# A change to a kernel

A Trainium2 kernel in Tile for eight cores. Each change is traced through the code before it is run; then its result is given, and at the end why.

## The inputs

From the reference program:

~~~python
D_MODEL = 1024
BATCH = 1
SEQ = 512
DEPTH = 1
HEAD_DIM = 64
N_HEADS_SB = 8
N_HEADS_FOX = 8
D_SB = N_HEADS_SB * HEAD_DIM
D_FOX = N_HEADS_FOX * HEAD_DIM
D_MIX = D_SB + D_FOX
D_IN = 3 * D_SB + 3 * D_FOX + N_HEADS_FOX
D_FF = 2816
D_PLE = 256
BLOCK_Q = 128
EPS = 1e-6
FFN_RES_WEIGHT = 0.5
FORGET_BIAS_INIT = 3.0
kernel_name = "hybrid_stickbreak_fox_macaron_block"
_drawn_inputs = setup_float32
def setup_float32(seed: int = 0) -> dict:
    key = jax.random.key(0)
    ks = iter(jax.random.split(key, 32))
    def dense(shape, fan_in):
        return jax.random.normal(next(ks), (DEPTH,) + shape, jnp.float32) * (fan_in ** -0.5)
    def gain(dim):
        return 1.0 + 0.02 * jax.random.normal(next(ks), (DEPTH, dim), jnp.float32)
    inp = {}
    inp["x"] = jax.random.normal(next(ks), (BATCH, SEQ, D_MODEL), jnp.float32)
    inp["p"] = jax.random.normal(next(ks), (DEPTH, BATCH, SEQ, D_PLE), jnp.float32)
    inp["ffn1_pre_g"] = gain(D_MODEL)
    inp["ffn1_w_gate"] = dense((D_MODEL, D_FF), D_MODEL)
    inp["ffn1_w_up"] = dense((D_MODEL, D_FF), D_MODEL)
    inp["ffn1_w_down"] = dense((D_FF, D_MODEL), D_FF)
    inp["ffn1_post_g"] = gain(D_MODEL)
    inp["mix_pre_g"] = gain(D_MODEL)
    inp["w_in"] = dense((D_MODEL, D_IN), D_MODEL)
    inp["b_forget"] = FORGET_BIAS_INIT + 0.5 * jax.random.normal(next(ks), (DEPTH, N_HEADS_FOX), jnp.float32)
    inp["sb_group_g"] = gain(D_SB)
    inp["fox_group_g"] = gain(D_FOX)
    inp["w_out"] = dense((D_MIX, D_MODEL), D_MIX)
    inp["mix_post_g"] = gain(D_MODEL)
    inp["ffn2_pre_g"] = gain(D_MODEL)
    inp["ffn2_w_gate"] = dense((D_MODEL, D_FF), D_MODEL)
    inp["ffn2_w_up"] = dense((D_MODEL, D_FF), D_MODEL)
    inp["ffn2_w_down"] = dense((D_FF, D_MODEL), D_FF)
    inp["ffn2_post_g"] = gain(D_MODEL)
    inp["ple_pre_g"] = gain(D_MODEL)
    inp["w_ple_gate"] = dense((D_MODEL, D_MODEL), D_MODEL)
    inp["w_ple_proj"] = dense((D_PLE, D_MODEL), D_PLE)
    inp["ple_post_g"] = gain(D_MODEL)
    return inp
def setup_float32(seed=0):
    import zlib
    import numpy as np
    out = dict(_drawn_inputs(seed))
    spreads = {}
    factors = {'ffn1_pre_g': 3.938,
     'ffn1_post_g': 5.565,
     'mix_pre_g': 3.333,
     'sb_group_g': 23.919,
     'fox_group_g': 24.442,
     'mix_post_g': 12.32,
     'ffn2_pre_g': 24.019,
     'ffn2_post_g': 37.685,
     'ple_pre_g': 33.9,
     'ple_post_g': 24.111}
    for name, (base, spread) in spreads.items():
        noise = np.random.default_rng([zlib.crc32(name.encode()), seed]).standard_normal(out[name].shape)
        drawn = base * np.exp(spread * noise) if base else spread * noise
        out[name] = __import__('jax').numpy.asarray(drawn.astype(out[name].dtype))
    for name, factor in factors.items():
        out[name] = (out[name] * factor).astype(out[name].dtype)
    return out
def setup_inputs():
    return {k: jnp.asarray(v).astype(jnp.bfloat16) for k, v in setup_float32(0).items()}
~~~

## The kernel

This version passes the check below. Parts that the changes do not touch are left out, as marked.

~~~python
# ... lines 1 to 5 stand in the diff
F16 = mybir.dt.float16
F32 = mybir.dt.float32
EPS = 1e-6
ACT_SCALE = 2.0 ** -6
NEG = -1.0e30
AGC = ((0, 1), (1, 4), (4, 8))
RSC = ((0, 2), (2, 5), (5, 7), (7, 8))
LN_SET = "natural_log_exp_and_others"
def input_shard_spec():
    a = ("core_a", "core_b", "hbm")
    spec = {
        "p": (None, None, a, None),
# ... lines 18 to 24 left out
class Kernel:
    def __init__(self, tc, ins, outs, pool, pp):
        self.tc, self.nc, self.ins, self.out = tc, tc.nc, ins, outs[0]
        self.pool, self.pp = pool, pp
        self.n = 0
    def sb(self, shape, dt, name, tag=None):
        return self.pool.tile(shape, dt, name=name, tag=tag or name)
    def after(self, later, earlier):
        self.tc.add_manual_dep(
            later.ins,
            earlier.ins.name,
            mybir.DependencyInfo(mybir.DependencyClass.Sync, mybir.DependencyReason.DATA),
            reason="load order",
        )
    def mm(self, out, lhsT, rhs, start, stop, share=False):
        return self.nc.tensor.matmul(out, lhsT, rhs, start=start, stop=stop, skip_group_check=share)
    def buffers(self):
        sb = self.sb
        self.B = [self.pp.tile([128, 512], F32, name=f"bank{i}") for i in range(8)]
        self.rs = {}
        self.ag = {}
        for n in (1, 2):
            self.rs[n] = [sb([128, 8, b - a, 64], F16, f"rsin{n}_{a}") for a, b in RSC]
            self.ag[n] = [sb([128, b - a, 8, 64], F16, f"agin{n}_{a}") for a, b in AGC]
        self.oin = sb([128, 8, 64], F16, "oin")
        self.fin = sb([128, 8, 512], BF, "fin")
    def shared(self):
        t = self.rs[1] + self.ag[1] + [self.oin] + self.ag[2] + self.rs[2] + [self.fin]
        return [x[:] for x in t]
    def consts(self):
        nc, sb = self.nc, self.sb
        g = nc.gpsimd
        self.identb = sb([128, 128], BF, "identb")
        self.ident = sb([128, 128], F16, "ident")
        self.onesb = sb([128, 128], BF, "onesb")
# ... lines 60 to 62 left out
        self.un = sb([128, 128], F16, "un")
        self.negones = sb([128, 128], F16, "negones")
# ... lines 65 to 68 left out
        self.one32 = sb([1, 1], F32, "one32")
        nc.vector.memset(self.one32[:], 1.0)
        v = nc.vector
        v.memset(self.eps[:], EPS)
        v.memset(self.epss[:], EPS * ACT_SCALE * ACT_SCALE)
        self.wrm = sb([128, 512], BF, "wrm")
        self.twosb = sb([128, 128], BF, "twosb")
        v.memset(self.onesb[:], 1.0)
        v.memset(self.wrm[:], 0.0)
        v.memset(self.ident[:], 1.0)
        v.memset(self.twosb[:], 2.0)
        def sel(t, base, mult, step, op, fill, n=128):
            g.affine_select(out=t, in_=t, pattern=[[step, n]], compare_op=op, fill=fill, base=base, channel_multiplier=mult)
        sel(self.ident[:], 0, 1, -1, ALU.is_equal, 0.0)
        v.tensor_copy(self.identb[:], self.ident[:])
    def consts_late(self):
        nc = self.nc
        g, v = nc.gpsimd, nc.vector
        def sel(t, base, mult, step, op, fill, n=128):
            g.affine_select(out=t, in_=t, pattern=[[step, n]], compare_op=op, fill=fill, base=base, channel_multiplier=mult)
        g.memset(self.un[:], -1.0)
        sel(self.un[:], 0, 1, -1, ALU.is_ge, 0.0)
        g.memset(self.negones[:], -1.0)
        g.memset(self.masksb[:], 0.0)
        sel(self.masksb[:], 0, -1, 1, ALU.is_gt, NEG)
        g.memset(self.maskfx[:], 0.0)
        sel(self.maskfx[:], 0, 1, -1, ALU.is_ge, NEG)
        g.memset(self.tri[:], 1.0)
        sel(self.tri[:], 0, -1, 1, ALU.is_ge, 0.0, 512)
# ... lines 98 to 103 stand in the diff
    def load_first(self):
        nc, sb, ins = self.nc, self.sb, self.ins
        x = ins["x"]
        self.x = [sb([128, 1024], BF, f"x{i}", f"early{i}") for i in range(4)]
        self.gpre = sb([8, 128], BF, "gpre")
        self.wg, self.wu, self.wd = {}, {}, {}
        def ldx(i, h=None, eng=None):
            c = slice(0, 1024) if h is None else slice(h * 512, h * 512 + 512)
            (eng or nc.sync).dma_start(out=self.x[i][:, c], in_=x[0, i * 128:(i + 1) * 128, c])
# ... lines 113 to 121 stand in the diff
            self.load_gu(1, j)
    def alloc_ffn(self, n):
        self.wg[n] = [self.sb([128, 2, 352], BF, f"wg{n}_{j}", f"wg{j}") for j in range(4)]
        self.wu[n] = [self.sb([128, 2, 352], BF, f"wu{n}_{j}", f"wu{j}") for j in range(4)]
        self.wd[n] = self.sb([128, 3, 1024], BF, f"wd{n}", "wd")
    def load_gu(self, n, j):
        nc = self.nc
        r = slice(j * 256, (j + 1) * 256)
        a = nc.sync.dma_start(out=self.wg[n][j][:], in_=self.ins[f"ffn{n}_w_gate"][0, r, :].rearrange("(k p) f -> p k f", p=128))
        nc.sync.dma_start(out=self.wu[n][j][:], in_=self.ins[f"ffn{n}_w_up"][0, r, :].rearrange("(k p) f -> p k f", p=128))
        return a
    def load_down(self, n):
        nc = self.nc
        w = self.ins[f"ffn{n}_w_down"]
# ... lines 136 to 138 left out
    def load_small(self):
        nc, sb, ins = self.nc, self.sb, self.ins
        names = ["ffn1_post_g", "mix_pre_g", "mix_post_g", "ffn2_pre_g", "ffn2_post_g", "ple_pre_g"]
        self.gv = sb([56, 128], BF, "gv")
        for i, n in enumerate(names):
            nc.sync.dma_start(out=self.gv[i * 8:(i + 1) * 8, :], in_=ins[n][0, :].rearrange("(k p) -> k p", p=128))
        nc.sync.dma_start(out=self.gv[48:56, 0:64], in_=ins["sb_group_g"][0, :].rearrange("(k p) -> k p", p=64))
        nc.sync.dma_start(out=self.gv[48:56, 64:128], in_=ins["fox_group_g"][0, :].rearrange("(k p) -> k p", p=64))
        self.bfg = sb([128, 1], BF, "bfg")
        nc.sync.dma_start(out=self.bfg[:], in_=ins["b_forget"][0:1, 0:1].to_broadcast([128, 1]))
        self.xo = sb([64, 1024], BF, "xo")
        self.pid = nc.sync.partition_id()
        nc.sync.dma_start(out=self.xo[:], in_=ins["x"][0, bass.ds(self.pid * 64, 64), :])
    def load_win(self):
        nc, sb, ins = self.nc, self.sb, self.ins
        self.wq = sb([128, 8, 384], BF, "wq")
        self.wf = sb([128, 8, 1], BF, "wf")
        w = ins["w_in"]
        for s, b in enumerate((0, 3, 1, 4, 2, 5)):
            nc.sync.dma_start(
                out=self.wq[:, :, s * 64:(s + 1) * 64],
                in_=w[0, :, bass.ds(self.pid * 64 + b * 512, 64)].rearrange("(k p) f -> p k f", p=128),
            )
        nc.sync.dma_start(out=self.wf[:], in_=w[0, :, bass.ds(self.pid + 3072, 1)].rearrange("(k p) f -> p k f", p=128))
    def load_wout(self, gate):
        nc = self.nc
        self.wo = self.sb([128, 8, 1024], BF, "wo")
        w = self.ins["w_out"]
        for h in range(2):
            for s in range(0, 8, 4):
                r = slice(h * 512 + s * 64, h * 512 + (s + 4) * 64)
# ... lines 170 to 172 left out
                if h == 0 and s == 0:
                    self.after(d, gate)
    def load_ple(self, gate):
        nc, sb, ins = self.nc, self.sb, self.ins
        self.prow = sb([64, 256], BF, "prow")
        d = nc.sync.dma_start(out=self.prow[:], in_=ins["p"][0, 0, :, :])
        self.after(d, gate)
        self.wpp = sb([128, 2, 1024], BF, "wpp")
        nc.sync.dma_start(out=self.wpp[:], in_=ins["w_ple_proj"][0].rearrange("(k p) f -> p k f", p=128))
        self.gpo = sb([128, 512], BF, "gpo")
        for h in range(2):
            nc.sync.dma_start(
# ... lines 185 to 197 stand in the diff
        t = self.sb([128, ss.shape[1]], F32, f"ln{self.n}")
        nc.scalar.activation(t[:], ss, AF.Ln, bias=eps[:, 0:1], scale=scale)
        return nc.scalar.activation(out, t[:], AF.Exp, scale=-0.5)
    def warm(self, n, bank, cols=512):
        for _ in range(n):
            self.mm(self.B[bank][:, 0:cols], self.onesb[:], self.wrm[:, 0:cols], True, True)
    def prenorm_x(self):
        nc, B = self.nc, self.B
        self.hT = [self.sb([128, 8, 256], F16, f"hT{h}") for h in range(2)]
        self.gp = self.sb([128, 8], F32, "gp")
        self.xst = {}
        self.dg = [self.sb([128, 128], F16, f"dgx{i}") for i in range(4)]
    def stat_x(self, i):
# ... lines 211 to 216 left out
        nc.vector.tensor_tensor_reduce(
            out=j[:, 512:1024], in0=self.x[i][:, 512:1024], in1=self.x[i][:, 512:1024], scale=1.0 / 1024, scalar=EPS,
            op0=ALU.mult, op1=ALU.add, accum_out=b[:],
        )
        self.xst[i] = (a, b, r)
    def dg_x(self, tiles):
        nc = self.nc
        t = {i: self.sb([128, 1], F32, f"lnx{i}") for i in tiles}
        for i in tiles:
            a, b, r = self.xst[i]
            nc.scalar.activation(t[i][:], a[:], AF.Ln, bias=b[:, 0:1], scale=1.0 / 1024)
        for i in tiles:
            r = self.xst[i][2]
            nc.scalar.activation(r[:], t[i][:], AF.Exp, scale=-0.5)
        for i in tiles:
            nc.vector.tensor_scalar_mul(self.dg[i][:], self.ident[:], self.xst[i][2][:])
    def trans_x(self, half, kp, bank):
        st = self.B[bank]
        for i in range(2):
            for kk in range(2):
                k, c = kp * 2 + kk, kk * 256 + i * 128
                t = half * 2 + i
                self.mm(st[:, c:c + 128], self.x[t][:, k * 128:(k + 1) * 128], self.dg[t][:], True, True)
    def evac_x(self, half, kp, bank, eng):
        nc, st = self.nc, self.B[bank]
        k = kp * 2
        if eng is nc.scalar:
            for kk in range(2):
                nc.scalar.activation(
                    self.hT[half][:, k + kk, :], st[:, kk * 256:kk * 256 + 256], AF.Copy, scale=self.gp[:, k + kk:k + kk + 1]
                )
        else:
            for kk in range(2):
                nc.vector.tensor_scalar_mul(
                    self.hT[half][:, k + kk, :], st[:, kk * 256:kk * 256 + 256], self.gp[:, k + kk:k + kk + 1]
                )
    MS = ((0, 128), (128, 128), (256, 96))
    def gu(self, n, half, ks, rhs, ms=(0, 1, 2)):
        c = slice(half * 256, half * 256 + 256) if half is not None else slice(0, 512)
        for k in ks:
            for m in ms:
                o, w = self.MS[m]
                for t, bank in ((self.wg, m), (self.wu, 3 + m)):
                    self.mm(
                        self.B[bank][:w, c], t[n][k // 2][:, k % 2, o:o + w], rhs(k),
                        (k == 0) and half in (None, 0), k == 7, share=True,
                    )
    def silu(self, n, m):
        nc, B = self.nc, self.B
        o, w = self.MS[m]
        s = self.sb([128, 512], F16, f"silu{n}_{m}", f"silu{m}")
        nc.scalar.activation(s[:w, :], B[m][:w, :], AF.Silu)
        nc.vector.scalar_tensor_tensor(
            out=self.act[n][m][:w, :], in0=B[3 + m][:w, :], scalar=ACT_SCALE, in1=s[:w, :], op0=ALU.mult, op1=ALU.mult
        )
    DB = (6, 7, 0, 3, 1, 4, 2, 5)
    def down(self, n, cc, sem0):
        nc, B = self.nc, self.B
        def step(d, m):
            o, w = self.MS[m]
            self.mm(B[self.DB[d]][:], self.wd[n][:w, m, d * 128:(d + 1) * 128], self.act[n][m][:w, :], m == 0, m == 2)
# ... lines 278 to 281 left out
        for d in range(8):
            for m in range(2 if d < 6 else 0, 3):
                step(d, m)
            a, b = RSC[c]
            if d == a:
                sd = self.sb([128, 8, b - a, 64], F16, f"rsout{n}_{c}", f"rsout{c}")
            src = B[self.DB[d]][:].rearrange("p (s t) -> p s t", s=8)
            if d % 2 == 1:
                nc.scalar.copy(sd[:, :, d - a, :], src)
            else:
                nc.vector.tensor_copy(sd[:, :, d - a, :], src)
            if d == b - 1:
                k = cc.remote_dma_broadcast_einops(
                    self.rs[n][c][:], sd[:], remote_sem=cc.sems[sem0 + c], rearrange="R p S d t -> S p R d t"
                )
                cc.wait_inc(cc.sems[sem0 + c], k, acquire=[self.rs[n][c][:]])
                c += 1
    def chain_begin(self, tag, sf, st, gpost, gpp, gsq, xy):
        sb = self.sb
        return dict(
            tag=tag, sf=sf, st=st, gpost=gpost, gpp=gpp, gsq=gsq, xy=xy, first=True,
            u=sb([128, 8, 64], F16, f"u{tag}"),
            ug=sb([128, 8, 64], F16, f"ug{tag}"),
            sq=sb([128, 8, 64], BF, f"sq{tag}"),
            xu=sb([128, 8, 64], BF, f"xu{tag}"),
        )
    def chain_chunk(self, ch, f, k0, k1):
        nc = self.nc
        k = slice(k0, k1)
        n = k1 - k0
        f = f.rearrange("p (k t) -> p k t", k=n)
        def g(t):
            return t[:, k].unsqueeze(2).to_broadcast([128, n, 64])
# ... lines 315 to 333 stand in the diff
        r = sb([128, 64], F16, f"r{tag}")
        self.rstd(r[:], ch["sf"][:, 0:64], 1.0 / 1024, eps)
        q = [sb([128, 64], F32, f"q{tag}{i}") for i in range(4)]
        w = sb([128, 8, 64], F16, f"w{tag}")
        def wr(a, b):
            v.tensor_mul(w[:, a:b, :], ch["ug"][:, a:b, :], r[:].unsqueeze(1).to_broadcast([128, b - a, 64]))
        v.tensor_mul(q[0][:], st[:, 64:128], r[:])
        wr(0, 1)
        v.tensor_add(q[1][:], q[0][:], st[:, 128:192])
        wr(1, 2)
        v.tensor_mul(q[2][:], q[1][:], r[:])
        wr(2, 4)
        v.tensor_add(q[3][:], q[2][:], s0[:])
        r1 = sb([128, 64], F16, f"rn{tag}")
        self.rstd(r1[:], q[3][:], 1.0 / 1024, self.eps)
        wr(4, 8)
        v.tensor_add(w[:, 0:4, :], w[:, 0:4, :], xg[:, 0:4, :])
        v.tensor_add(w[:, 4:8, :], w[:, 4:8, :], xg[:, 4:8, :])
        h = sb([128, 8, 64], F16, f"h{tag}")
        for i, (a, b) in enumerate(AGC):
# ... lines 354 to 375 stand in the diff
        for R in range(8):
            self.mm(self.B[bank][:, 0:w], self.ident[:], self.rs[n][c][:, R, :, :], R == 0, R == 7)
        return self.B[bank][:, 0:w]
    def gather(self, cc, n, i, src, sem):
        k = cc.remote_dma_broadcast_einops(self.ag[n][i][:], src, remote_sem=cc.sems[sem], repeat="R p k t -> S p k R t")
        cc.wait_inc(cc.sems[sem], k, acquire=[self.ag[n][i][:]])
    def hk(self, n, k):
        for i, (a, b) in enumerate(AGC):
            if a <= k < b:
                return self.ag[n][i][:, k - a, :, :].rearrange("p r t -> p (r t)")
    def qkv(self):
        nc, B, sb = self.nc, self.B, self.sb
        def qk(k):
            h = self.hk(1, k)
            self.mm(B[0][:], self.wq[:, k, 0:128], h, k == 0, k == 7)
            self.mm(B[1][:], self.wq[:, k, 128:256], h, k == 0, k == 7)
        def vf(k):
            h = self.hk(1, k)
            for i in range(4):
                bank, o = B[2 + i // 2], (i % 2) * 129
                first = k == 0 and i % 2 == 0
                self.mm(bank[:, o:o + 128], h[:, i * 128:(i + 1) * 128], self.wq[:, k, 256:384], first, k == 7, share=True)
                self.mm(bank[:, o + 128:o + 129], h[:, i * 128:(i + 1) * 128], self.wf[:, k, :], False, k == 7, share=True)
# ... lines 399 to 405 left out
        self.q = sb([128, 512], F16, "q")
        self.k = sb([128, 512], F16, "k")
        self.v = sb([128, 4, 128], F16, "v")
# ... lines 409 to 411 left out
        for i in range(2):
            fv = B[2 + i][:, 0:258].rearrange("p (i c) -> p i c", i=2)
            nc.scalar.activation(spf[:, 2 * i:2 * i + 2], fv[:, :, 128], AF.Softplus, bias=self.negb[:], scale=-1.0)
# ... lines 415 to 422 left out
    def attention(self):
        nc, B, sb = self.nc, self.B, self.sb
        q, k, v = self.q, self.k, self.v
        z = [B[4][:, 0:512], B[5][:, 0:384], B[6][:, 0:256], B[6][:, 256:384]]
        for j in (2, 3, 1, 0):
            self.mm(z[j], k[0:64, j * 128:(j + 1) * 128], q[0:64, j * 128:512], j != 3, False, share=True)
            self.mm(z[j][:, 0:128], self.identb[:], self.masksb[:], False, False, share=True)
        sp = [sb([128, 512 - j * 128], F16, f"sp{j}") for j in range(4)]
        for j in (3, 2, 1, 0):
            nc.scalar.activation(sp[j][:], z[j], AF.Softplus)
        nc.scalar.preload_act_table_set(LN_SET)
        L = [B[2][:, 256:384], B[2][:, 0:256], B[1][:, 0:384], B[0][:, 0:512]]
        for n, (hi, i) in enumerate([(t, i) for i in range(4) for t in self.fhl]):
# ... lines 436 to 444 stand in the diff
            nl[i] = sb([128, w], F32, f"nl{i}")
            nm[i] = sb([128, 1], F32, f"nm{i}")
# ... lines 447 to 465 stand in the diff
        def norm(i):
# ... lines 467 to 473 stand in the diff
            src = L[i].rearrange("p (j c) -> p j c", c=128)
            dst = PT[:, 0:i + 1, i * 128:(i + 1) * 128]
            if eng is nc.scalar:
                nc.scalar.copy(dst, src)
            else:
                nc.vector.tensor_copy(dst, src)
        def pv(i):
            for j in range(i + 1):
                self.mm(ofx[:, i * 128:(i + 1) * 128], v[:, j, 64:128], PT[:, j, i * 128:(i + 1) * 128], j == 0, j == i)
        norm(3)
        norm(2)
# ... lines 485 to 500 stand in the diff
        nc, B, sb = self.nc, self.B, self.sb
        ss = B[7][:, 0:64]
        sq = sb([128, 8, 64], BF, "sqo")
        w = sb([128, 8, 64], F16, "wo_")
        nc.scalar.activation(sq[:, 0:4, :], self.oin[:, 0:4, :], AF.Square)
        nc.vector.tensor_mul(sq[:, 4:8, :], self.oin[:, 4:8, :], self.oin[:, 4:8, :])
        for kk in range(8):
            self.mm(ss, self.blkb[:], sq[:, kk, :], kk == 0, kk == 7)
        nc.vector.tensor_mul(w[:], self.oin[:], self.gg.unsqueeze(2).to_broadcast([128, 8, 64]))
        r = sb([128, 64], F16, "ro")
        self.rstd(r[:], ss, 1.0 / 512, self.eps)
        mg = sb([128, 8, 64], F16, "mg")
        for h in range(2):
            k = slice(h * 4, h * 4 + 4)
            nc.vector.tensor_mul(mg[:, k, :], w[:, k, :], r[:].unsqueeze(1).to_broadcast([128, 4, 64]))
        self.mg = mg
    def mix_out(self, c, bank):
        m = self.B[bank][:, 0:128]
        for dd in range(2):
            d = c * 2 + dd
            for s in range(8):
                self.mm(
                    m[:, dd * 64:dd * 64 + 64], self.wo[:, s, d * 128:(d + 1) * 128], self.mg[:, s, :],
                    s == 0 and dd == 0, s == 7, share=True,
                )
        return m
    def run(self, cc):
        nc, B, sb = self.nc, self.B, self.sb
        A, V = nc.scalar, nc.vector
        self.act = {n: [sb([128, 512], F16, f"act{n}_{m}", f"act{m}") for m in range(3)] for n in (1, 2)}
        self.load_first()
        nc.scalar.preload_act_table_set(LN_SET)
        self.consts()
        self.prenorm_x()
# ... lines 535 to 548 stand in the diff
        self.evac_x(0, 2, 2, A)
        self.evac_x(0, 3, 5, V)
        self.stat_x(3)
        self.dg_x((2, 3))
        nc.scalar.preload_act_table(AF.Silu)
        self.consts_late()
        def hA(k):
            return self.hT[0][:, k, :]
# ... lines 557 to 563 stand in the diff
        self.gu(1, 0, (4, 5), hA)
        for kp in (2, 3):
            self.trans_x(1, kp, stage[kp][0])
            self.evac_x(1, kp, *stage[kp])
        self.gu(1, 0, (6, 7), hA)
        self.gu(1, 1, (0, 1, 2), hB)
        self.mm(B[7][:, 0:56], self.gv[:], self.identb[0:56, 0:56], True, True)
        gt = sb([128, 56], F32, "gt")
        V.tensor_copy(gt[:], B[7][:, 0:56])
        self.gg = gt[:, 48:56]
        g1post, gmpre, gmpost, g2pre, g2post, gppre = (gt[:, i * 8:(i + 1) * 8] for i in range(6))
        for t in (g1post, g2post):
            V.tensor_scalar_mul(t, t, 0.5)
# ... lines 577 to 582 stand in the diff
        V.tensor_scalar_mul(self.negb[:], self.bfg[:], -1.0)
        xp = B[6][:].rearrange("p (k t) -> p k t", k=8)
        for k in range(8):
            self.mm(xp[:, k, :], self.xo[:, k * 128:(k + 1) * 128], self.identb[0:64, 0:64], k == 0, k == 7, share=True)
        xT = sb([128, 8, 64], BF, "xT")
        V.tensor_copy(xT[:], xp)
        xsq = sb([128, 8, 64], BF, "xsq")
        V.tensor_mul(xsq[:], xT[:], xT[:])
        xg = sb([128, 8, 64], F16, "xg0")
        V.tensor_mul(xg[:], xT[:], gmpre.unsqueeze(2).to_broadcast([128, 8, 64]))
        xy = sb([128, 8, 64], F16, "xy0")
        V.tensor_mul(xy[:], xT[:], g1post.unsqueeze(2).to_broadcast([128, 8, 64]))
        self.gu(1, 1, (3,), hB)
        self.gu(1, 1, (4, 5, 6, 7), hB, (0,))
        self.silu(1, 0)
        self.gu(1, 1, (4, 5, 6, 7), hB, (1,))
        self.silu(1, 1)
        for k in range(8):
            self.mm(B[7][:, 64:128], self.onesb[:], xsq[:, k, :], k == 0, k == 7)
        self.gu(1, 1, (4, 5, 6, 7), hB, (2,))
        s0 = sb([128, 64], F32, "s0")
        V.tensor_copy(s0[:], B[7][:, 64:128])
        self.silu(1, 2)
        nc.scalar.preload_act_table_set(LN_SET)
        self.down(1, cc, 0)
        redb = (6, 0, 1, 7)
        ch = self.chain_begin("f1", B[2], B[3], g1post, gpp[0], gs[:, 0:8], xy)
# ... lines 610 to 624 stand in the diff
        self.load_ple(gate)
        for j in range(4):
            self.load_gu(2, j)
        self.load_down(2)
        so = self.attention()
        k = cc.remote_dma_broadcast_einops(self.oin[:], so[:], remote_sem=cc.sems[7], rearrange="R p S t -> S p R t")
        cc.wait_inc(cc.sems[7], k, acquire=[self.oin[:]])
        pT = sb([128, 2, 64], BF, "pT")
# ... lines 633 to 658 stand in the diff
        for m in range(3):
            self.gu(2, None, (4, 5, 6, 7), h2, (m,))
# ... lines 661 to 673 stand in the diff
        two = sb([128, 1], BF, "two")
        V.memset(two[:], 2.0 / 1024)
        mhalf = sb([128, 1], F32, "mhalf")
# ... lines 677 to 728 stand in the diff
        V.scalar_tensor_tensor(out=q[0][:], in0=sc[:, 1:2], scalar=r[:], in1=sc[:, 2:3], op0=ALU.mult, op1=ALU.add)
        V.scalar_tensor_tensor(out=q[1][:], in0=q[0][:], scalar=r[:], in1=s2T[:], op0=ALU.mult, op1=ALU.add)
        r3 = sb([128, 1], F32, "r3p")
        rpow(r3[:], q[1][:])
# ... lines 733 to 748 stand in the diff
        em = sb([128, 1], F32, "em")
        V.tensor_scalar_add(em[:], B[0][:, 0:1], EPS)
# ... lines 751 to 767 stand in the diff
~~~

## The check

Each version is built for the chip and then run in the instruction-level simulator with its race detector on. The run must end, and the outputs must be finite and agree with the reference within bounds. A version can fail by a data race, a semaphore race, a deadlock, NaN or inf, wrong values, a read of memory that it has not written, or a refusal by the build. The simulator fills memory that was never written with NaN and refuses most reads of bytes that still belong to an earlier tile. Tile gives a tile its slot at its first write; tiles of one tag take their slots in the order in which the code first writes them, while other ready work may be reordered; a deadlock over slots is found when the kernel is built. The race detector takes semaphore waits and drains, with what follows from them, as order. Queue order serves between TensorE's matmuls and transposes, except in the row-tile case below; on another engine it does not order a compute instruction's write after an earlier compute instruction's read, whatever the distance. It also counts as data races, when nothing orders them, two engines on one PSUM bank and 32-partition quadrant, reads included; two matmuls from different row tiles of one tiling mode into one bank and quadrant; and two Pool instructions in which different Q7 cores both read or both write the same 16 partitions, the cores being counted from each operand's start partition. A wait on an engine's compute instruction covers its earlier compute instructions. Most reads of SBUF or PSUM bytes last written under another tensor's name are refused, padding included.

## Change 1, to the kernel above

~~~diff
--- before.py
+++ after.py
@@ -1,5 +1,6 @@
 import concourse.bass as bass
 from concourse import mybir
+from concourse.libnrt import PhysicalAddress, get_dma_mask_from_physical, logical_to_physical_core_id
 AF = mybir.ActivationFunctionType
 ALU = mybir.AluOpType
 BF = mybir.dt.bfloat16
@@ -98,6 +99,7 @@
         g.memset(self.blkb[:], 0.0)
         g.memset(self.blkb[0:64, 0:64], 1.0)
         g.memset(self.blkb[64:128, 64:128], 1.0)
+        g.memset(self.fin[:], 0.0)
         g.memset(self.pair[:], 0.0)
         for b in (-64, 0, 64):
             sel(self.pair[:], b, 1, -1, ALU.not_equal, 1.0 / 1024)
@@ -113,9 +115,9 @@
         ldx(0, 0)
         ldx(0, 1)
         ldx(1)
+        nc.sync.dma_start(out=self.gpre[:], in_=ins["ffn1_pre_g"][0, :].rearrange("(k p) -> k p", p=128))
         self.alloc_ffn(1)
         self.load_gu(1, 0)
-        nc.sync.dma_start(out=self.gpre[:], in_=ins["ffn1_pre_g"][0, :].rearrange("(k p) -> k p", p=128))
         ldx(2)
         ldx(3)
         for j in range(1, 4):
@@ -185,13 +187,11 @@
                 out=self.gpo[h * 64:(h + 1) * 64, :],
                 in_=ins["ple_post_g"][0:1, h * 512:(h + 1) * 512].to_broadcast([64, 512]),
             )
-    def load_pleg(self, gate):
+    def load_pleg(self):
         nc, sb, ins = self.nc, self.sb, self.ins
         self.wpg = [sb([128, 1024], BF, f"wpg{k}", f"early{k}") for k in range(8)]
         for k in range(8):
-            d = nc.sync.dma_start(out=self.wpg[k][:], in_=ins["w_ple_gate"][0, k * 128:(k + 1) * 128, :])
-            if k == 0:
-                self.after(d, gate)
+            nc.sync.dma_start(out=self.wpg[k][:], in_=ins["w_ple_gate"][0, k * 128:(k + 1) * 128, :])
     def rstd(self, out, ss, scale, eps):
         nc = self.nc
         self.n += 1
@@ -315,19 +315,17 @@
         nc.scalar.activation(ch["sq"][:, k, :], f, AF.Square)
         nc.vector.tensor_mul(ch["xu"][:, k, :], f, ch["xy"][:, k, :])
         nc.vector.tensor_mul(ch["ug"][:, k, :], f, g(ch["gpp"]))
-        nc.vector.tensor_mul(ch["u"][:, k, :], f, g(ch["gpost"]))
-    def chain_sums(self, ch, k0, k1):
-        sf, st, first = ch["sf"], ch["st"], ch["first"]
         for kk in range(k0, k1):
-            self.mm(sf[:, 0:64], self.onesb[:], ch["sq"][:, kk, :], first and kk == k0, kk == 7)
+            nc.scalar.activation(ch["u"][:, kk, :], f[:, kk - k0, :], AF.Copy, scale=ch["gpost"][:, kk:kk + 1])
+    def sums_f(self, ch, k0, k1):
         for kk in range(k0, k1):
-            self.mm(
-                st[:, 64:128], ch["gsq"][:, kk:kk + 1].to_broadcast([128, 128]), ch["sq"][:, kk, :],
-                first and kk == k0, kk == 7, share=True,
-            )
+            self.mm(ch["sf"][:, 0:64], self.onesb[:], ch["sq"][:, kk, :], kk == 0, kk == 7)
+    def sums_s(self, ch, k0, k1):
+        st = ch["st"]
+        for kk in range(k0, k1):
+            self.mm(st[:, 64:128], ch["gsq"][:, kk:kk + 1].to_broadcast([128, 128]), ch["sq"][:, kk, :], kk == 0, kk == 7, share=True)
         for kk in range(k0, k1):
             self.mm(st[:, 128:192], self.twosb[:], ch["xu"][:, kk, :], False, kk == 7, share=True)
-        ch["first"] = False
     def chain_end(self, ch, eps, xg, s0, send):
         nc, sb, tag, st = self.nc, self.sb, ch["tag"], ch["st"]
         v = nc.vector
@@ -354,22 +352,30 @@
             v.tensor_mul(h[:, a:b, :], w[:, a:b, :], r1[:].unsqueeze(1).to_broadcast([128, b - a, 64]))
             send(i, h[:, a:b, :])
         return r, q[3]
-    def chain_x(self, ch, r, x, gnext, gpnext, scale=1.0):
+    def chain_x(self, ch, r, x):
         nc, sb, tag = self.nc, self.sb, ch["tag"]
         v = nc.vector
         t = sb([128, 8, 64], F16, f"t{tag}")
         xn = sb([128, 8, 64], F32, f"x{tag}")
-        x16 = sb([128, 8, 64], F16, f"x16{tag}")
-        xg = sb([128, 8, 64], F16, f"xg{tag}")
-        xy = sb([128, 8, 64], F16, f"xy{tag}")
         v.tensor_mul(t[:], ch["u"][:], r[:].unsqueeze(1).to_broadcast([128, 8, 64]))
         v.tensor_add(xn[:], t[:], x[:])
-        nc.scalar.copy(x16[:], xn[:])
-        v.scalar_tensor_tensor(
-            out=xg[:], in0=xn[:], scalar=scale, in1=gnext.unsqueeze(2).to_broadcast([128, 8, 64]), op0=ALU.mult, op1=ALU.mult
+        return xn
+    def times(self, name, x, g, scale=1.0):
+        t = self.sb([128, 8, 64], F16, name)
+        self.nc.vector.scalar_tensor_tensor(
+            out=t[:], in0=x[:], scalar=scale, in1=g.unsqueeze(2).to_broadcast([128, 8, 64]), op0=ALU.mult, op1=ALU.mult
         )
-        v.tensor_mul(xy[:], xn[:], gpnext.unsqueeze(2).to_broadcast([128, 8, 64]))
-        return xn, x16, xg, xy
+        return t
+    def gate_mm(self, out, src, ks):
+        for k in ks:
+            for h in range(2):
+                self.mm(
+                    out[h * 64:(h + 1) * 64, :], src[:, k, :], self.wpg[k][:, h * 512:(h + 1) * 512], k == 0, k == 7, share=True
+                )
+    def back(self, src, dst):
+        for k in range(8):
+            h = k // 4
+            self.mm(dst[h * 64:(h + 1) * 64, (k % 4) * 128:(k % 4 + 1) * 128], src[:, k, :], self.ident[:], True, True)
     def reduce_rs(self, n, c, bank):
         a, b = RSC[c]
         w = (b - a) * 64
@@ -436,9 +442,18 @@
             self.mm(B[7][:, i * 128:512], hi[:, i:i + 1].to_broadcast([128, 128]), self.tri[:, 0:512 - i * 128], n == 0, n == 7)
         cb = sb([128, 512], F32, "cb")
         nc.vector.tensor_copy(cb[:], B[7][:])
-        for i in (3, 2, 1, 0):
+        def logits(i):
             self.mm(L[i], q[64:128, i * 128:(i + 1) * 128], k[64:128, 0:(i + 1) * 128], i != 0, False, share=True)
             self.mm(L[i][:, i * 128:(i + 1) * 128], self.identb[:], self.maskfx[:], False, True, share=True)
+        def un(j):
+            for jj in range(3, j, -1):
+                self.mm(z[j][:, (jj - j) * 128:], self.negones[:], sp[jj][:], False, False, share=True)
+            self.mm(z[j], self.un[:], sp[j][:], False, True, share=True)
+        logits(3)
+        un(3)
+        un(2)
+        for i in (2, 1, 0):
+            logits(i)
         nl, nm, P, ssum = [None] * 4, [None] * 4, [None] * 4, [None] * 4
         for i in (3, 2, 1, 0):
             w = (i + 1) * 128
@@ -447,19 +462,21 @@
             nc.vector.tensor_tensor_reduce(
                 out=nl[i][:], in0=L[i], in1=cb[:, 0:w], scale=-1.0, scalar=3.0e38, op0=ALU.add, op1=ALU.min, accum_out=nm[i][:]
             )
-        for j in (3, 2, 1, 0):
-            for jj in range(3, j, -1):
-                self.mm(z[j][:, (jj - j) * 128:], self.negones[:], sp[jj][:], False, False, share=True)
-            self.mm(z[j], self.un[:], sp[j][:], False, True, share=True)
+        for j in (1, 0):
+            un(j)
         dg = {}
+        a = [sb([128, 512 - j * 128], F16, f"a{j}") for j in range(4)]
+        def aexp(j):
+            nc.scalar.activation(a[j][:], z[j], AF.Exp)
+        aexp(3)
+        aexp(2)
         for i in (3, 2, 1, 0):
             w = (i + 1) * 128
             P[i] = sb([128, w], F16, f"P{i}")
             ssum[i] = sb([128, 1], F32, f"ssum{i}")
             nc.scalar.activation(P[i][:], nl[i][:], AF.Exp, bias=nm[i][:], scale=-1.0, accum_out=ssum[i][:])
-        a = [sb([128, 512 - j * 128], F16, f"a{j}") for j in range(4)]
-        for j in range(4):
-            nc.scalar.activation(a[j][:], z[j], AF.Exp)
+        aexp(1)
+        aexp(0)
         osb, ofx = B[3][0:64, :], B[7][64:128, :]
         so = sb([128, 8, 64], F16, "so")
         PT = sb([128, 4, 512], F16, "PT")
@@ -467,7 +484,7 @@
             rc = sb([128, 1], F32, f"rc{i}")
             dg[i] = sb([128, 128], F16, f"dg{i}")
             nc.vector.reciprocal(rc[:], ssum[i][:])
-            nc.gpsimd.tensor_scalar_mul(dg[i][:], self.ident[:], rc[:])
+            nc.vector.tensor_scalar_mul(dg[i][:], self.ident[:], rc[:])
             for j in range(i + 1):
                 self.mm(L[i][:, j * 128:(j + 1) * 128], P[i][:, j * 128:(j + 1) * 128], dg[i][:], True, True)
         def back(i, eng):
@@ -485,16 +502,16 @@
         back(3, nc.vector)
         norm(1)
         back(2, nc.vector)
+        norm(0)
         pv(3)
-        norm(0)
-        back(1, nc.vector)
+        back(1, nc.scalar)
         back(0, nc.vector)
         pv(2)
         for j in range(4):
             self.mm(osb[:, j * 128:512], v[:, j, 0:64], a[j][:], j == 0, j == 3)
+        nc.scalar.copy(so[0:64].rearrange("p s t -> p (s t)"), osb)
         pv(1)
         pv(0)
-        nc.scalar.copy(so[0:64].rearrange("p s t -> p (s t)"), osb)
         nc.vector.tensor_copy(so[64:128].rearrange("p s t -> p (s t)"), ofx)
         return so
     def group_norm(self):
@@ -535,14 +552,15 @@
         self.load_small()
         self.load_down(1)
         self.load_win()
-        self.warm(12, 0)
+        self.load_pleg()
+        self.warm(11, 0)
         self.stat_x(0)
         self.stat_x(1)
         self.dg_x((0, 1))
+        self.mm(B[1][:, 0:8], self.gpre[:], self.identb[0:8, 0:8], True, True)
+        V.tensor_copy(self.gp[:], B[1][:, 0:8])
         for kp in range(4):
             self.trans_x(0, kp, (6, 7, 2, 5)[kp])
-        self.mm(B[1][:, 0:8], self.gpre[:], self.identb[0:8, 0:8], True, True)
-        V.tensor_copy(self.gp[:], B[1][:, 0:8])
         self.evac_x(0, 0, 6, A)
         self.evac_x(0, 1, 7, V)
         self.stat_x(2)
@@ -557,7 +575,8 @@
         def hB(k):
             return self.hT[1][:, k, :]
         stage = ((6, A), (7, V), (6, A), (7, V))
-        self.gu(1, 0, (0, 1, 2, 3), hA)
+        self.gu(1, 0, (0, 1, 2, 3), hA, (0, 1))
+        self.gu(1, 0, (0, 1, 2, 3), hA, (2,))
         for kp in (0, 1):
             self.trans_x(1, kp, stage[kp][0])
             self.evac_x(1, kp, *stage[kp])
@@ -577,6 +596,8 @@
         gpp = [sb([128, 8], F32, f"gpp{i}") for i in range(3)]
         for t, a, b, f in zip(gpp, (g1post, gmpost, g2post), (gmpre, g2pre, gppre), (1.0, 1.0, 0.5)):
             V.scalar_tensor_tensor(out=t[:], in0=a, scalar=f, in1=b, op0=ALU.mult, op1=ALU.mult)
+        gph = sb([128, 8], F32, "gph")
+        V.tensor_scalar_mul(gph[:], gppre, 0.5)
         gs = sb([128, 56], BF, "gs")
         V.tensor_mul(gs[:], gt[:], gt[:])
         self.negb = sb([128, 1], F32, "negb")
@@ -610,15 +631,20 @@
         for c in range(4):
             f = self.reduce_rs(1, c, redb[c])
             self.chain_chunk(ch, f, *RSC[c])
-            if c > 0:
-                self.chain_sums(ch, *RSC[c - 1])
-            if c == 2:
-                self.warm(2, 4)
-        self.chain_sums(ch, *RSC[3])
+            if c == 1:
+                self.sums_f(ch, *RSC[0])
+                self.sums_s(ch, *RSC[0])
+        self.sums_f(ch, 2, 8)
+        self.sums_s(ch, 2, 8)
         self.warm(14, 4)
         r, s0 = self.chain_end(ch, self.epss, xg, s0, lambda i, h: self.gather(cc, 1, i, h, 4 + i))
         gate = nc.scalar.preload_act_table(AF.Softplus)
-        x1, x16, xg, xy = self.chain_x(ch, r, xT, g2pre, gmpost)
+        x1 = self.chain_x(ch, r, xT)
+        x16 = sb([128, 8, 64], F16, "x16")
+        nc.scalar.copy(x16[:], x1[:])
+        xg = self.times("xg1", x1, g2pre)
+        xy = self.times("xy1", x1, gmpost)
+        xgp = self.times("xgp", x1, gppre, 0.5)
         self.qkv()
         self.alloc_ffn(2)
         self.load_wout(gate)
@@ -633,26 +659,44 @@
         for j in range(2):
             self.mm(B[1][:, j * 64:(j + 1) * 64], self.prow[:, j * 128:(j + 1) * 128], self.identb[0:64, 0:64], True, True)
         V.tensor_copy(pT[:], B[1][:, 0:128].rearrange("p (j t) -> p j t", j=2))
+        self.gate_mm(B[6], xgp, range(8))
+        pas = sb([128, 512], F32, "pas", "junk1")
+        x2T = sb([128, 512], F32, "x2T", "junk0")
+        ppg = sb([128, 512], F32, "ppg")
+        self.group_norm()
+        A.copy(pas[:], B[6][:])
         for j in range(2):
             for h in range(2):
                 self.mm(B[0][h * 64:(h + 1) * 64, :], pT[:, j, :], self.wpp[:, j, h * 512:(h + 1) * 512], j == 0, j == 1, share=True)
-        ppg = sb([128, 512], F32, "ppg")
-        self.group_norm()
+        self.back(x16, B[1])
         V.tensor_scalar_mul(ppg[:], B[0][:], 0.5)
-        self.warm(2, 1)
-        ch = self.chain_begin("m2", B[7], B[3], gmpost, gpp[1], gs[:, 16:24], xy)
-        mb = (4, 5, 6, 2)
+        A.copy(x2T[:], B[1][:])
+        ch = self.chain_begin("m2", B[0], B[1], gmpost, gpp[1], gs[:, 16:24], xy)
+        mb = (4, 5, 2, 3)
         for c in range(4):
             m = self.mix_out(c, mb[c])
             self.chain_chunk(ch, m, c * 2, c * 2 + 2)
-            if c > 0:
-                self.chain_sums(ch, c * 2 - 2, c * 2)
-        self.chain_sums(ch, 6, 8)
-        self.warm(12, 1)
+        ugp = sb([128, 8, 64], F16, "ugp")
+        for k in range(8):
+            A.activation(ugp[:, k, :], ch["u"][:, k, :], AF.Copy, scale=gph[:, k:k + 1])
+        self.sums_f(ch, 0, 8)
+        self.sums_s(ch, 0, 8)
+        self.gate_mm(B[6], ugp, range(8))
+        self.back(ch["u"], B[7])
+        self.warm(2, 2)
         r, s2 = self.chain_end(ch, self.eps, xg, s0, lambda i, h: self.gather(cc, 2, i, h, 8 + i))
-        gate = nc.scalar.preload_act_table(AF.Silu)
-        x2, x16, xgh, xy = self.chain_x(ch, r, x1, gppre, g2post, 0.5)
-        self.load_pleg(gate)
+        for h in range(2):
+            self.mm(B[2][h * 64:(h + 1) * 64, 0:1], r[0:1, :], self.ident[0:1, 0:1], h == 0, True, share=True)
+            self.mm(B[2][h * 64:(h + 1) * 64, 1:2], s2[0:1, :], self.one32[0:1, 0:1], False, True, share=True)
+        rs2 = sb([128, 2], F32, "rs2T")
+        A.copy(rs2[:], B[2][:, 0:2])
+        nc.scalar.preload_act_table(AF.Silu)
+        x2 = self.chain_x(ch, r, x1)
+        xy = self.times("xy2", x2, g2post)
+        V.scalar_tensor_tensor(out=pas[:], in0=B[6][:], scalar=rs2[:, 0:1], in1=pas[:], op0=ALU.mult, op1=ALU.add)
+        V.scalar_tensor_tensor(out=x2T[:], in0=B[7][:], scalar=rs2[:, 0:1], in1=x2T[:], op0=ALU.mult, op1=ALU.add)
+        s2T = sb([128, 1], F32, "s2T")
+        V.tensor_scalar(out=s2T[:], in0=rs2[:, 1:2], scalar1=1.0 / 1024, scalar2=EPS, op0=ALU.mult, op1=ALU.add)
         def h2(k):
             return self.hk(2, k)
         self.gu(2, None, (0, 1, 2, 3), h2)
@@ -661,13 +705,7 @@
             self.silu(2, m)
         nc.scalar.preload_act_table_set("exp_and_others")
         self.down(2, cc, 11)
-        pa, pb, ut, st = B[7], B[3], B[5], B[1]
-        def gate_mm(out, src, ks, k0=0):
-            for k in ks:
-                for h in range(2):
-                    self.mm(
-                        out[h * 64:(h + 1) * 64, :], src[:, k, :], self.wpg[k][:, h * 512:(h + 1) * 512], k == 0, k == 7, share=True
-                    )
+        pb, ut, st, s1p = B[3], B[5], B[1], B[7]
         st2 = sb([128, 8, 2], BF, "st2")
         V.memset(st2[:], 1.0 / 1024)
         V.tensor_scalar_mul(st2[:, :, 1], gs[:, 32:40], 1.0 / 1024)
@@ -677,52 +715,30 @@
         V.memset(mhalf[:], -0.5)
         def rpow(out, ms):
             nc.gpsimd.tensor_tensor(out=out, in0=ms, in1=mhalf[:], op=ALU.pow)
-        ch = self.chain_begin("f3", None, st, g2post, gpp[2], None, xy)
+        ch = self.chain_begin("f3", None, None, g2post, gpp[2], None, xy)
         redb = (6, 0, 4, 2)
-        s1p = B[6]
-        def sums(c):
-            for k in range(*RSC[c]):
+        def sums(a, b):
+            for k in range(a, b):
                 for h in range(2):
                     o = st[h * 64:(h + 1) * 64]
                     self.mm(o[:, 0:2], ch["sq"][:, k, :], st2[:, k, :], k == 0, k == 7, share=True)
-            for k in range(*RSC[c]):
+            for k in range(a, b):
                 for h in range(2):
                     o = s1p[h * 64:(h + 1) * 64]
-                    self.mm(o[:, 256:257], ch["xu"][:, k, :], two[:], k == 0, k == 7, share=True)
-        def back(src, dst, ks):
-            for k in ks:
-                h = k // 4
-                self.mm(dst[h * 64:(h + 1) * 64, (k % 4) * 128:(k % 4 + 1) * 128], src[:, k, :], self.ident[:], True, True)
-        x2T = sb([128, 512], F32, "x2T", "junk0")
-        pas = sb([128, 512], F32, "pas", "junk1")
-        s2T = sb([128, 1], F32, "s2T")
-        back(x16, ut, range(8))
-        for h in range(2):
-            self.mm(st[h * 64:(h + 1) * 64, 0:1], s2[0:1, :], self.one32[0:1, 0:1], True, True)
-        nc.scalar.copy(x2T[:], ut[:])
-        V.tensor_scalar(out=s2T[:], in0=st[:, 0:1], scalar1=1.0 / 1024, scalar2=EPS, op0=ALU.mult, op1=ALU.add)
+                    self.mm(o[:, 0:1], ch["xu"][:, k, :], two[:], k == 0, k == 7, share=True)
         for c in range(4):
             f = self.reduce_rs(2, c, redb[c])
             self.chain_chunk(ch, f, *RSC[c])
-            if c == 0:
-                gate_mm(pa, xgh, range(0, 3))
             if c == 1:
-                gate_mm(pa, xgh, range(3, 6))
-                sums(0)
-            if c == 2:
-                gate_mm(pa, xgh, range(6, 8))
-                sums(1)
-                A.copy(pas[:], pa[:])
-        gate_mm(pb, ch["ug"], range(*RSC[0]))
-        sums(2)
-        sums(3)
-        for c in range(1, 4):
-            gate_mm(pb, ch["ug"], range(*RSC[c]))
-        back(ch["u"], ut, range(8))
+                sums(0, 2)
+                self.gate_mm(pb, ch["ug"], range(0, 2))
+        sums(2, 8)
+        self.gate_mm(pb, ch["ug"], range(2, 8))
+        self.back(ch["u"], ut)
         sc = sb([128, 3], F32, "scp")
         V.tensor_scalar_add(sc[:, 0:1], st[:, 0:1], EPS * ACT_SCALE * ACT_SCALE)
         V.tensor_copy(sc[:, 1:2], st[:, 1:2])
-        V.tensor_copy(sc[:, 2:3], s1p[:, 256:257])
+        V.tensor_copy(sc[:, 2:3], s1p[:, 0:1])
         r = sb([128, 1], F32, "rf3")
         rpow(r[:], sc[:, 0:1])
         q = [sb([128, 1], F32, f"qp{i}") for i in range(2)]
@@ -733,16 +749,17 @@
         ty = sb([128, 2, 512], F32, "ty", "hT0")
         xe = sb([128, 2, 512], F32, "xe", "hT1")
         t, y, x3, e = ty[:, 0, :], ty[:, 1, :], xe[:, 0, :], xe[:, 1, :]
-        V.scalar_tensor_tensor(out=t, in0=pb[:], scalar=r[:], in1=pas[:], op0=ALU.mult, op1=ALU.add)
-        nc.scalar.activation(y, t, AF.Tanh, scale=r3[:])
-        V.scalar_tensor_tensor(out=x3, in0=ut[:], scalar=r[:], in1=x2T[:], op0=ALU.mult, op1=ALU.add)
+        H = [slice(h * 256, h * 256 + 256) for h in range(2)]
+        for c in H:
+            V.scalar_tensor_tensor(out=t[:, c], in0=pb[:, c], scalar=r[:], in1=pas[:, c], op0=ALU.mult, op1=ALU.add)
+            nc.scalar.activation(y[:, c], t[:, c], AF.Tanh, scale=r3[:])
         ej = sb([128, 512], F32, "ej", "junk1")
         e2 = sb([128, 512], BF, "e2")
         es = sb([128, 2], F32, "es2")
-        for h in range(2):
-            c = slice(h * 256, h * 256 + 256)
+        for h, c in enumerate(H):
             V.scalar_tensor_tensor(out=e[:, c], in0=y[:, c], scalar=1.0, in1=ppg[:, c], op0=ALU.add, op1=ALU.mult)
             nc.scalar.activation(e2[:, c], e[:, c], AF.Square, accum_out=es[:, h:h + 1])
+        V.scalar_tensor_tensor(out=x3, in0=ut[:], scalar=r[:], in1=x2T[:], op0=ALU.mult, op1=ALU.add)
         V.tensor_mul(ej[:], e, self.gpo[:])
         for h in range(2):
             self.mm(B[0][:, 0:1], self.pair[:], es[:, h:h + 1], h == 0, h == 1)
@@ -751,17 +768,35 @@
         re = sb([128, 1], F32, "re")
         rpow(re[:], em[:])
         fo = sb([128, 512], BF, "fo")
-        V.scalar_tensor_tensor(out=fo[:], in0=ej[:], scalar=re[:], in1=x3, op0=ALU.mult, op1=ALU.add)
-        k = cc.remote_dma_broadcast_einops(self.fin[:], fo[:], remote_sem=cc.sems[15], repeat="R p c -> S p R c")
-        cc.wait_inc(cc.sems[15], k, acquire=[self.fin[:]])
-        for h, eng in ((0, nc.sync), (1, nc.scalar)):
-            eng.dma_start(
-                out=self.out[0, :, h * 512:(h + 1) * 512].rearrange("(r t) c -> t r c", t=64), in_=self.fin[h * 64:(h + 1) * 64]
-            )
+        for c in H:
+            V.scalar_tensor_tensor(out=fo[:, c], in0=ej[:, c], scalar=re[:], in1=x3[:, c], op0=ALU.mult, op1=ALU.add)
+        self.collect(cc, fo, H)
+    def collect(self, cc, fo, H):
+        nc, tc = self.nc, self.tc
+        for i, c in enumerate(H):
+            sem = cc.sems[15 + i]
+            for arm in tc.SwitchCoreId([mybir.EngineType.Pool], n=512):
+                rank = arm.logical % 8
+                base = arm.logical - rank
+                phys = [logical_to_physical_core_id(base + q, arm.node_id_4, trn_type="TRN2") for q in range(8)]
+                dst = PhysicalAddress.from_phys(phys[0], node_id=arm.node_id_4)
+                cc.remote_dma(
+                    self.fin[:, rank, c], fo[:, c], remote_sem=sem, pid=dst.pnc, routing_id=dst.rid,
+                    dma_engine_mask=get_dma_mask_from_physical(phys[rank], phys[0]),
+                )
+                if rank == 0:
+                    total = sum(bin(get_dma_mask_from_physical(p, phys[0])).count("1") for p in phys)
+                    cc.wait_inc(sem, total, acquire=[self.fin[:]])
+        for c in H:
+            for h, eng in ((0, nc.sync), (1, nc.scalar)):
+                eng.dma_start(
+                    out=self.out[0, :, h * 512 + c.start:h * 512 + c.stop].rearrange("(r t) c -> t r c", t=64),
+                    in_=self.fin[h * 64:(h + 1) * 64, :, c],
+                )
 def kernel(tc, ins, outs):
     with tc.sbuf_pool(name="sb", bufs=1) as pool, tc.psum_pool(name="ps", bufs=1) as pp:
         k = Kernel(tc, ins, outs, pool, pp)
         k.buffers()
         with tc.manual_schedule():
-            with tc.collective(replica_groups=[list(range(8))], shared_outs=k.shared(), sems=16) as cc:
+            with tc.collective(replica_groups=[list(range(8))], shared_outs=k.shared(), sems=17) as cc:
                 k.run(cc)
~~~

### Trace

1. Hunks in order.
 - Imports `libnrt` address helpers.
 - `consts_late`: Pool memset of `fin` ([128,8,512] bf16).
 - `load_first`: `gpre` is loaded earlier.
 - `load_pleg` loses its gate; tags early0..7.
 - `chain_chunk`: `u` moves to ScalarE, per k. `chain_sums` splits into `sums_f` and `sums_s`.
 - `chain_x` is cut down; `times`, `gate_mm` and `back` are added.
 - Attention: `logits`, `un`, `aexp`, `norm(0)` and the `so` copy are reordered; `dg` goes to VectorE.
 - `run`: `load_pleg` goes before the warm-up; 11 warms; the `gp` matmul goes earlier; `gu` is split; `gph` is added.
 - f1 and m2 chains: new banks 0, 1, 2, 3, 6, 7; `rs2T`, `pas`, `x2T` come earlier.
 - f3: `s1p` is bank 7; sums are regrouped; the tail is halved.
 - `collect`: sends to one core; sems 15 and 16 of 17.

2. Early `load_pleg`. `wpg[0..3]` take tags early0..early3, held by `x[0..3]`, with bufs=1, and their DMAs are now written before the readers `stat_x` and `trans_x`. Can this lock? First writes within a tag keep code order: x0, then wpg0. wpg0's DMA waits on sync for x0's last reader, which is in `trans_x(0, 3, 5)`; wpg3 waits for `trans_x(1, 3, ...)`. Those readers need x, `gpre`, `ident`, and, on the TensorE queue ahead of them, `wg[1]`, `wu[1]`. All but `ident`, which `consts` builds, are loaded on sync before `load_pleg`: `load_first`, `load_small`, `load_down(1)`, `load_win`. Behind it on sync stand only `wo`, `prow`, `wpp`, `gpo`, FFN2 weights and outputs, none of which feeds an x reader. There is no cycle among the queues. What remains open is whether `manual_schedule()` lets other engines pass the waiting DMA.

3. Prologue. `gpre` precedes wg on the queue, and `self.mm(B[1][:, 0:8], ...)` precedes the evacuations that use `gp`. Staging banks are 6, 7, 2, 5; `gu` with ms (0,1) opens 0, 3, 1, 4, then ms (2,) opens 2 and 5 after their evacuation. k=0 carries start in each. Sound.

4. `chain_chunk`: `f[:, kk - k0, :]` is [128,64] PSUM fp32, `scale` is an fp32 [128,1] column of `gt`, output f16 in SBUF. This is legal on ScalarE. In chunk (2,5) kk−k0 runs 0, 1, 2; in (7,8) it is 0. ScalarE and VectorE share the bank for reading; Tile tracks bank overlap and serializes the pair.

5. Sums. For f1, `sums_f(0,2)` then `(2,8)`: start only at kk=0, stop at 7. `sums_s(0,2)`: columns 64:128 start at kk=0 and clear all bits of bank 3; columns 128:192 with start False overwrite at kk=0, then add. The call (2,8) has no start, so nothing is cleared. For m2 the bank is 1, same flags. `first` is left unused. Closed by `kk == 0, kk == 7, share=True`.

6. Attention. Bank 2: L[1] uses start True, then L[0] uses start False; order 3, 2, 1, 0 keeps L[1] first, so L[0] finds clear bits. `un(3)` and `un(2)` accumulate in bank 6 without start after Softplus has read z. `aexp(3)` reads `sp`-corrected z. `norm(0)` clears bank 2's bits before `back(1)` reads, but data stay, as the Trainium skill states in its PSUM page (bits only). `P[i]` is produced before `norm`. `back(1, nc.scalar)` takes the printed scalar branch.

7. Gate algebra. x2 = u·r + x1. `xgp` = 0.5·x1·gppre, `ugp` = u·0.5·gppre, so `pas` = B6·r + pas equals the former gate term; `x2T` = B7·r + back(x1). Range: m has spread about 24, u about 24·12.3=295; five sigma times 17 is about 25,000, below fp16's maximum. `pas` and `x2T` reuse junk tags after `stat_x`; `ej` takes junk1 after both `t` halves have read `pas`.

8. Banks in m2. `gate_mm(B[6], xgp)` comes after `aexp` has read z; `A.copy(pas)` precedes the second `gate_mm(B[6], ugp)`, which restarts at k=0 on both halves. B0 gives `ppg`, then becomes sf; B1 gives pT, then x2T, then st. B7 holds `ss`, read in `group_norm`, then receives `back(ch["u"])`. Each reuse is a tracked dependency on the bank tile.

9. `rs2T`: for h=1 start is False in partitions 64–127. Does stale data get added? The writer just before on TensorE is `self.warm(2, 2)`, a 512-column matmul of ones by `wrm`, memset to 0.0, with start True. So bank 2 holds zeros with bits set; h=1 adds onto zero in both columns. h=0 clears its own quadrants; column 1 then overwrites. The values come out exact. Rows of `r` and `s2` are equal across partitions through the ones matmuls, so row 0 serves.

10. f3. Sums (0,2), then (2,8), in banks 1 and 7; `pb` in bank 3 likewise; k=0 start, k=7 stop. Reduction banks 6, 0, 4, 2 are distinct from 1, 3, 5, 7. `s1p[:, 0:1]` is read where it is written. `sums` reads `sq` and `xu` after their chunks.

11. `collect`. `fo[:, c]` is [128,256]; `fin[:, rank, c]` matches. Sems 15 and 16 exist with `sems=17`. Receiver total is the sum over eight senders of mask bits, the same masks the senders pass. Only rank 0 waits, and only rank 0 receives. The outputs read [64,8,256] into `t r c` of 256 columns: equal shapes, disjoint pieces.

12. Is `fin` written everywhere before it is read? On ranks 1..7 nothing arrives; the Pool memset of all 128 partitions is the writer under the same name, so the read is finite. Those ranks store zeros to their own `out`. Whether the comparison takes core 0 alone is not in the printed lines.

13. Memset against remote writes on rank 0. The memset is early on Pool. Remote writes to `fin` come after each sender received rank 0's FFN2 pieces, which rank 0 sends after dozens of later steps. If the receive waits sit on Pool, a consumer's wait on them covers the memset only where Pool has itself waited for the memset or a later compute instruction of its own, or drained; that placement is not printed. No later local write to `fin` exists.

14. Space: wpg's slots existed; apart from renamed tiles, the new ones are `xgp`, `ugp` at 1 KiB each and a few columns, while two chain tiles vanish.

15. Forecast: every changed accumulation closes, and the check should be met. The riskiest new access is the start-False matmul in `rs2T`, closed by `self.warm(2, 2)`; behind it stand wpg's early slot wait and the zero outputs on ranks 1..7.

Verdict before the run: it passes the check (chance of passing: 69 in 100).

### Result

The version passed the check.

## Why change 1 passed

A near version read memory that it had not written, or went out of bounds:

~~~text
concourse.bass_interp.WorkerFailure: Worker process crashed during simulation: 2 (exit code 1), 3 (exit code 1), 4 (exit code 1), 5 (exit code 1), 6 (exit code 1), 7 (exit code 1), 8 (exit code 1)
Worker 2 raised RuntimeError: Attempt to read data for sbuf tensor fin_123 (id: 21) accessed memory that's uninitialized
(The other workers' errors are in this exception's `raised`, and on stderr.)
~~~

From that version to this one:

~~~diff
--- before.py
+++ after.py
@@ -100,4 +100,5 @@
         g.memset(self.blkb[0:64, 0:64], 1.0)
         g.memset(self.blkb[64:128, 64:128], 1.0)
+        g.memset(self.fin[:], 0.0)
         g.memset(self.pair[:], 0.0)
         for b in (-64, 0, 64):
~~~

The change replaces the broadcast `cc.remote_dma_broadcast_einops(self.fin[:], fo[:], ...)`, which filled `fin` on every core, by `collect`, in which every arm sends `self.fin[:, rank, c]` to `phys[0]` alone. Only `if rank == 0` announces a count. Yet all eight cores run the two `eng.dma_start` loops that read `self.fin[h * 64:(h + 1) * 64, :, c]`. On seven cores nothing arrives, so those reads depend on another writer under the name `fin`.

The line that supplies it is `g.memset(self.fin[:], 0.0)` in `consts_late`: all 128 partitions, all eight slots, all 512 columns. The near version lacks only that line. Its workers 2 to 8, seven of the eight, crashed; the quoted one, worker 2, says `sbuf tensor fin_123` was "uninitialized". The deciding rule, that unwritten SBUF may as a rule not be read, comes from the check and the message.

On core 0 the eight senders fill all eight slots for both column halves, and `acquire=[self.fin[:]]` holds the output reads for both counts. In the kernel before the change, the broadcast with `repeat="R p c -> S p R c"` wrote `fin` on every core, so no memset was needed there. The seven other cores now store zeros, and the version passed.

On a chip. No chip run of this version is shown, and a pass in the simulator leaves that open.

The trace in hindsight. The forecast was right. Step 12 decided it: it asked who writes `fin` on ranks 1 to 7 and found the Pool memset, the line the near version lacks. The last step nevertheless ranked "The riskiest new access is the start-False matmul in `rs2T`" first and left `fin` behind it; the near run shows `fin` to be the access that breaks. Step 13's "If the receive waits sit on Pool" has no such case: `wait_inc` by default executes nothing and holds no engine. Step 11's "Only rank 0 waits" is true of the announcement alone: the output reads stand after the join of the arms, where they wait for the largest count that any arm announces, and on ranks 1 to 7 the join itself pads the semaphore up to that count, so those reads go ahead although nothing arrives. Step 1 is wrong to give the f1 chain new banks: `self.chain_begin("f1", B[2], B[3], g1post, gpp[0], gs[:, 0:8], xy)` and `redb = (6, 0, 1, 7)` are unchanged, and only m2 moves. The pass settles the comparison doubt of step 12, the slot-wait doubt of step 2 and, for the race detector, the memset ordering of step 13. Step 7's spread for m is an estimate without a printed derivation.

To carry over. When a broadcast into a buffer becomes a send to one core while every core still runs the code that reads that buffer, check which line writes every byte of it on the cores that no longer receive.
